# A change to a kernel

A Trainium2 kernel in Tile for eight cores. Each change is traced through the code before it is run; then its result is given, and at the end why.

## The inputs

From the reference program:

~~~python
D_MODEL = 1024
BATCH = 1
SEQ = 1024
DEPTH = 1
D_MIX = D_MODEL
D_RWKV = D_MIX // 2
D_S5 = D_MIX - D_RWKV
RWKV_HEAD = 64
N_RWKV_HEADS = D_RWKV // RWKV_HEAD
LORA_W = 64
LORA_A = 64
LORA_G = 128
S5_CH = 16
N_S5_GROUPS = D_S5 // S5_CH
S5_STATE = 64
D_FF = ((8 * D_MODEL // 3 + 255) // 256) * 256
D_SHIFT = 3 * D_RWKV + LORA_W + LORA_A + LORA_G
D_IN = D_SHIFT + D_S5
NORM_EPS = 1e-6
LNX_EPS = 64e-5
DT_MIN = 1e-3
DT_MAX = 1e-1
kernel_name = "hybrid_rwkv7_s5_adaln_block"
~~~

The reference program's inputs, by name, type and shape, before any split over the cores:

~~~text
x: bfloat16 [1, 1024, 1024]
c: bfloat16 [1, 1024]
w_ada: bfloat16 [1, 1024, 6144]
b_ada: bfloat16 [1, 6144]
w_in: bfloat16 [1, 1024, 2304]
mu_shift: bfloat16 [1, 1792]
rw_w0: bfloat16 [1, 512]
rw_w2: bfloat16 [1, 64, 512]
rw_a0: bfloat16 [1, 512]
rw_a2: bfloat16 [1, 64, 512]
rw_g2: bfloat16 [1, 128, 512]
rw_k_k: bfloat16 [1, 512]
rw_k_a: bfloat16 [1, 512]
rw_r_k: bfloat16 [1, 8, 64]
rw_lnx_w: bfloat16 [1, 512]
rw_lnx_b: bfloat16 [1, 512]
s5_a_re: bfloat16 [1, 32, 64]
s5_a_im: bfloat16 [1, 32, 64]
s5_log_dt: bfloat16 [1, 32]
s5_b_re: bfloat16 [1, 32, 64, 16]
s5_b_im: bfloat16 [1, 32, 64, 16]
s5_c_re: bfloat16 [1, 32, 16, 64]
s5_c_im: bfloat16 [1, 32, 16, 64]
s5_d: bfloat16 [1, 32, 16]
s5_w_glu: bfloat16 [1, 512, 512]
s5_b_glu: bfloat16 [1, 512]
s5_gain: bfloat16 [1, 512]
w_out: bfloat16 [1, 1024, 1024]
ffn_w_gate: bfloat16 [1, 1024, 2816]
ffn_w_up: bfloat16 [1, 1024, 2816]
ffn_w_down: bfloat16 [1, 2816, 1024]
final_gain: bfloat16 [1024]
~~~

## The kernel

This version passes the check below. Parts that the changes do not touch are left out, as marked.

~~~python
import math
from contextlib import ExitStack
import numpy as np
import concourse.bass as bass
import concourse.tile as tile
from concourse import mybir
from concourse.kernels.custom_comms.mesh import (
    tile_mesh_allgather_device,
    tile_mesh_alltoall_device,
)
F32, BF = mybir.dt.float32, mybir.dt.bfloat16
AF = mybir.ActivationFunctionType
OP = mybir.AluOpType
AX = mybir.AxisListType
C8 = ("core_a", "core_b", "hbm")
GROUPS = [list(range(8))]
C0 = 0.5 * math.exp(-0.5)
INV2PI = 1.0 / (2.0 * math.pi)
MAGIC = 12582912.0
D, T, FF, NF = 1024, 1024, 2816, 22
NI = 152
NCB, NCF = NI + 1920, 536
def tables(nc):
    p = np.arange(128)[:, None]
    s = p % 64
    q = np.arange(128)[None, :]
    t = np.arange(64)[None, :]
    cb = np.zeros((128, NCB), np.float32)
    cb[:, 0:128] = np.eye(128)
    cb[0:32, 128:132] = (p % 4 == np.arange(4))[0:32]
    cb[0:64, 132:140] = (p % 8 == np.arange(8))[0:64]
    cb[0:4, 140:144] = 0.125 * np.eye(4)
    cb[0:8, 144:152] = 0.125 * np.eye(8)
    c = cb[:, NI:]
    c[0:64, 1856:1920] = np.eye(64) - 1.0 / 64
    c[:, 0:64] = s == t
    for m in range(4):
        c[:, 64 + 64 * m:128 + 64 * m] = (t > s) if m % 2 == 0 else (t >= s)
    c[:, 320:384] = t < s
    blk = lambda j: (s >> j) == (t >> j)
    for j in range(6):
        c[:, 384 + 64 * j:448 + 64 * j] = blk(j + 1) & ~blk(j)
    for g in range(4):
        for k in range(16):
            c[64 + 16 * g + k, 768 + 240 * g + 112 + k] = 1.0
    for j in range(128):
        c[j % 16, 1728 + j] = 1.0
    cf = np.zeros((128, NCF), np.float32)
    same = (p // 64) == (q // 64)
    cf[:, 0:128] = -C0 * (same & (q >= p))
    cf[:, 128:256] = -C0 * (same & (q > p))
    cf[:, 256:384] = -C0 * (same & (q < p))
    cf[0:64, 384] = -C0
    cf[64:128, 385] = -C0
    cf[:, 386] = -C0 * (s[:, 0] + 1)
    cf[:, 387] = C0 * (s[:, 0] + 1)
    cf[:, 388] = -C0 * s[:, 0]
    cf[:, 389] = C0 * (s[:, 0] - 63)
    cf[:, 390] = -64 * C0
    cf[:, 391:400] = np.arange(9)
    cf[:, 400:408] = np.arange(7, -1, -1)
    cf[:, 408:536] = np.arange(1, 129)
    cb = np.ascontiguousarray(cb.astype(mybir.dt.np(BF)))
    return nc.inline_tensor(cb, name="const_bf"), nc.inline_tensor(cf, name="const_f32")
def input_shard_spec():
    v = (None, C8)
    return {
        "c": v, "w_ada": (None, C8, None),
        "rw_w0": v, "rw_a0": v, "rw_k_k": v, "rw_k_a": v, "rw_lnx_w": v, "rw_lnx_b": v,
        "rw_r_k": (None, C8, None),
        "rw_w2": (None, None, C8), "rw_a2": (None, None, C8), "rw_g2": (None, None, C8),
        "s5_a_re": (None, C8, None), "s5_a_im": (None, C8, None), "s5_log_dt": v,
        "s5_b_re": (None, C8, None, None), "s5_b_im": (None, C8, None, None),
        "s5_c_re": (None, C8, None, None), "s5_c_im": (None, C8, None, None),
        "s5_d": (None, C8, None),
    }
def kernel(tc, ins, outs):
    nc = tc.nc
    out = outs[0]
    V, A, G, PE, SP = nc.vector, nc.scalar, nc.gpsimd, nc.tensor, nc.sync
    es = ExitStack()
    with es:
        P = es.enter_context(tc.tile_pool(name="persist", bufs=1))
        M_es = es.enter_context(ExitStack())
        M = M_es.enter_context(tc.tile_pool(name="mid", bufs=1))
        pss = es.enter_context(tc.tile_pool(name="ps", bufs=2, space=bass.MemoryType.PSUM))
        def sm(name, shape, dt=F32, tag="sm"):
            return pss.tile(shape, dt, name=name, tag=tag, bufs=2 if tag == "sm" else 3)
        def pt(shape, dt, name):
            return P.tile(shape, dt, name=name)
        def mm(o, l, r, start=True, stop=True):
            return PE.matmul(o, lhsT=l, rhs=r, start=start, stop=stop, skip_group_check=True)
        def tt(e, o, a, b, op):
            return e.tensor_tensor(out=o, in0=a, in1=b, op=op)
        def stt(e, o, a, s, b, op0, op1, **kw):
            return e.scalar_tensor_tensor(out=o, in0=a, scalar=s, in1=b, op0=op0, op1=op1, **kw)
        def ts(e, o, a, s1, s2=None, op0=OP.mult, op1=None):
            if op1 is None:
                return e.tensor_scalar(out=o, in0=a, scalar1=s1, scalar2=None, op0=op0)
            return e.tensor_scalar(out=o, in0=a, scalar1=s1, scalar2=s2, op0=op0, op1=op1)
        def after(a, b):
            tc.add_manual_dep(a.ins, b.ins.name, mybir.DependencyInfo(
                mybir.DependencyClass.NoSync, mybir.DependencyReason.DATA), reason="order")
        pid = SP.partition_id()
        F_es = es.enter_context(ExitStack())
        F = F_es.enter_context(tc.tile_pool(name="ffnw", bufs=1, side="right"))
        FB = 9
        wgate = F.tile([128, 8, FB * 128], BF, name="wgate")
        wup = F.tile([128, 8, FB * 128], BF, name="wup")
        E_es = es.enter_context(ExitStack())
        E = E_es.enter_context(tc.tile_pool(name="early", bufs=1, side="right"))
        def mt(shape, dt, name):
            return M.tile(shape, dt, name=name)
        def et(shape, dt, name):
            return E.tile(shape, dt, name=name)
        c_bf = et([128, 1], BF, "c_bf")
        SP.dma_start(out=c_bf[:], in_=ins["c"][0, :].rearrange("(p o) -> p o", o=1))
        wada = E.tile([128, 6144], BF, name="wada")
        SP.dma_start(out=wada[:, 0:2048], in_=ins["w_ada"][0, :, 0:2048])
        bada1 = E.tile([4, 512], BF, name="bada1")
        A.dma_start(out=bada1[:], in_=ins["b_ada"][0, 0:2048].rearrange("(b f) -> b f", f=512))
        cb_d, cf_d = tables(nc)
        idt = pt([128, NI], BF, "idt")
        A.dma_start(out=idt[:], in_=cb_d[:, 0:NI])
        ident = idt[:, 0:128]
        sel4, sel8 = idt[0:32, 128:132], idt[0:64, 132:140]
        ei4, ei8 = idt[0:4, 140:144], idt[0:8, 144:152]
        xb = E.tile([128, 8, D], BF, name="xb", tag="xb")
        for i in range(4):
            SP.dma_start(out=xb[:, 2 * i:2 * i + 2, :],
                         in_=ins["x"][0, 256 * i:256 * i + 256, :].rearrange("(n p) d -> p n d", p=128))
        spar = mt([128, 3, 2], BF, "spar")
        for n, k in enumerate(["s5_a_re", "s5_a_im"]):
            G.dma_start(out=spar[:, n, :], in_=ins[k][0].rearrange("(q h) p -> (h p) q", h=2))
        for h in range(2):
            G.dma_start(out=spar[h * 64:(h + 1) * 64, 2, :],
                        in_=ins["s5_log_dt"][0:1, :].rearrange("o (q h) -> o h q", h=2)[:, h, :].to_broadcast([64, 2]))
        sb = mt([128, 2, 2, 16], BF, "sb")
        for n, k in enumerate(["s5_b_re", "s5_b_im"]):
            G.dma_start(out=sb[:, n], in_=ins[k][0].rearrange("(q h) p c -> (h p) q c", h=2))
        scn = mt([64, 2, 2, 64], BF, "scn")
        for n, k in enumerate(["s5_c_re", "s5_c_im"]):
            G.dma_start(out=scn[:, n], in_=ins[k][0].rearrange("g c p -> (g c) p").unsqueeze(1).to_broadcast([64, 2, 64]))
        sd = mt([16, 4], BF, "sd")
        A.dma_start(out=sd[:], in_=ins["s5_d"][0].rearrange("g c -> c g"))
        mu = et([128, 4], BF, "mu")
        V.memset(mu[:], 0.0)
        c4 = et([128, 16], BF, "c4")
        c8 = et([128, 64], BF, "c8")
        V.memset(c4[:], 0.0)
        V.memset(c8[:], 0.0)
        A.activation(c4[:, 0:16:5], c_bf[:].to_broadcast([128, 4]), AF.Silu)
        A.activation(c8[:, 0:64:9], c_bf[:].to_broadcast([128, 8]), AF.Silu)
        ada1 = E.tile([4, 512], BF, name="ada1")
        ada2 = E.tile([8, 512], BF, name="ada2")
        adaG1 = E.tile([32, 512], BF, name="adaG1")
        adaG2 = M.tile([64, 512], BF, name="adaG2")
        pa = sm("pa", [128, 512], F32, "rb")
        for b in range(4):
            mm(pa[0:4, :], c4[:, 4 * b:4 * b + 4], wada[:, b * 512:(b + 1) * 512], b == 0, False)
        mm(pa[0:4, :], ei4, bada1[:], False, True)
        with tc.high_priority():
            A.copy(out=ada1[:], in_=pa[0:4, :])
            A.copy(out=mu[0:1, 0:1], in_=ada1[0:1, 0:1])
        tile_mesh_allgather_device(tc, adaG1[:], ada1[:], "R p f -> S (R p) f", replica_groups=GROUPS)
        mus = ins["mu_shift"][0, :].rearrange("(p o) -> p o", o=1)
        SP.dma_start(out=mu[0:64, 0:1], in_=mus[bass.ds(pid * 64, 64), :])
        SP.dma_start(out=mu[64:128, 0:1], in_=mus[bass.ds(pid * 64 + 512, 64), :])
        SP.dma_start(out=mu[0:64, 1:2], in_=mus[bass.ds(pid * 64 + 1024, 64), :])
        SP.dma_start(out=mu[:, 2:4], in_=ins["mu_shift"][0, 1536:1792].rearrange("(n p) -> p n", p=128))
        win = E.tile([128, 8, 512], BF, name="win", tag="win")
        w_in = ins["w_in"][0].rearrange("(n p) c -> p n c", p=128)
        SP.dma_start(out=win[:, :, 256:512], in_=w_in[:, :, 1536:1792])
        for n in range(3):
            SP.dma_start(out=win[:, :, n * 64:(n + 1) * 64], in_=w_in[:, :, bass.ds(pid * 64 + n * 512, 64)])
        SP.dma_start(out=win[:, :, 192:256], in_=w_in[:, :, bass.ds(pid * 64 + 1792, 64)])
        cf_t = mt([128, NCF], F32, "cf_t")
        SP.dma_start(out=cf_t[:], in_=cf_d[:, :])
        cb_t = mt([128, NCB - NI], BF, "cb_t")
        SP.dma_start(out=cb_t[:], in_=cb_d[:, NI:NCB])
        SP.dma_start(out=wada[:, 2048:6144], in_=ins["w_ada"][0, :, 2048:6144])
        bada2 = E.tile([8, 512], BF, name="bada2")
        SP.dma_start(out=bada2[:], in_=ins["b_ada"][0, 2048:6144].rearrange("(b f) -> b f", f=512))
        w2a2 = mt([128, 128], BF, "w2a2")
        V.memset(w2a2[:], 0.0)
        SP.dma_start(out=w2a2[0:64, 0:64], in_=ins["rw_w2"][0])
        SP.dma_start(out=w2a2[64:128, 64:128], in_=ins["rw_a2"][0])
        w0a0 = mt([1, 128], BF, "w0a0")
        SP.dma_start(out=w0a0[:, 0:64], in_=ins["rw_w0"][:, :])
        SP.dma_start(out=w0a0[:, 64:128], in_=ins["rw_a0"][:, :])
        g2 = mt([128, 64], BF, "g2")
        SP.dma_start(out=g2[:], in_=ins["rw_g2"][0])
        vec5 = mt([128, 5, 64], BF, "vec5")
        for n, k in enumerate(["rw_k_k", "rw_k_a", "rw_lnx_w", "rw_lnx_b"]):
            SP.dma_start(out=vec5[:, n, :], in_=ins[k][0:1, :].to_broadcast([128, 64]))
        SP.dma_start(out=vec5[:, 4, :], in_=ins["rw_r_k"][0].to_broadcast([128, 64]))
        KK, KA, LNW, LNB, RK = (vec5[:, n:n + 1, :] for n in range(5))
        KAn = mt([128, 1, 64], BF, "KAn")
        ones1 = pt([1, 128], BF, "ones1")
# ... lines 200 to 208 left out
        cen = cb_t[:, 1856:1920]
        tris = [cf_t[:, k * 128:(k + 1) * 128] for k in range(3)]
        chind = cf_t[:, 384:386]
        bias = cf_t[:, 386:391]
        t17 = cf_t[:, 391:408]
        tk = cf_t[:, 408:536]
        hT = E.tile([128, 8, T], BF, name="hT")
        ss = et([128, 8], F32, "ss")
        rs = et([128, 8], F32, "rs")
        sq = E.tile([128, D], BF, name="sq")
        sq2 = E.tile([128, D], BF, name="sq2")
        for i in range(8):
            if i % 2 == 0:
                A.activation(sq[:], xb[:, i, :], AF.Square, accum_out=ss[:, i:i + 1])
            else:
                last_sq = stt(V, sq2[:], xb[:, i, :], 1.0, xb[:, i, :], OP.mult, OP.mult, accum_out=ss[:, i:i + 1])
                sl = slice(i - 1, i + 1)
                ts(G, rs[:, sl], ss[:, sl], 1.0 / D, 1e-6, OP.mult, OP.add)
                tt(G, rs[:, sl], rs[:, sl], nhalf[:, sl], OP.pow)
                for i2 in (i - 1, i):
                    xn = E.tile([128, D], BF, name="xn", tag="xn", bufs=2)
                    last_xn = ts(V, xn[:], xb[:, i2, :], rs[:, i2:i2 + 1])
                    px = sm("px", [128, 8, 128], BF, "ra")
                    for d in range(8):
                        last_px = PE.transpose(px[:, d, :], xn[:, d * 128:(d + 1) * 128], ident)
                    e_ = hT[:, :, i2 * 128:(i2 + 1) * 128]
                    if i2 % 2 == 0:
                        A.copy(out=e_, in_=px[:])
                    else:
                        V.tensor_copy(out=e_, in_=px[:])
        sp32 = mt([128, 3, 2], F32, "sp32")
        after(V.tensor_copy(out=sp32[:], in_=spar[:]), last_sq)
        are, aim = sp32[:, 0, :], sp32[:, 1, :]
        dt_ = et([128, 2], F32, "dt_")
# ... lines 243 to 246 left out
        stt(V, cyc[:], dt_[:], INV2PI, aim, OP.mult, OP.mult)
        def frac(e, o, i, add, tmp):
            ts(e, o, i, add, None, OP.add)
            ts(e, tmp, o, MAGIC, -MAGIC, OP.add, OP.add)
            tt(e, o, o, tmp, OP.subtract)
# ... lines 252 to 276 left out
        pw9 = mt([128, 2, 2, 17], F32, "pw9")
        A.activation(pw9[:], ph9[:], AF.Sin, scale=2 * math.pi)
        A.activation(rot[:], rot[:], AF.Sin, scale=2 * math.pi)
        for r in range(2):
            tt(V, pw9[:, r], pw9[:, r], mag[:], OP.mult)
        V.tensor_copy(out=r8[:].unsqueeze(2), in_=mag[:, :, 8:9])
        pm = sm("pm", [128, 16], F32, "rb")
        for k in range(4):
            mm(pm[:, k:16:4], adaG1[:, k * 128:(k + 1) * 128], sel4)
        modm = et([128, 8], F32, "modm")
        shb = et([128, 8], BF, "shb")
        A.copy(out=shb[:], in_=pm[:, 0:8])
        ts(V, modm[:], pm[:, 8:16], 1.0, None, OP.add)
        wins = E.tile([128, 8, 512], BF, name="wins")
        for d in range(8):
            if d % 4 == 3:
                A.activation(wins[:, d, :], win[:, d, :], AF.Identity, scale=modm[:, d:d + 1])
            else:
                ts(V, wins[:, d, :], win[:, d, :], modm[:, d:d + 1])
        mu32 = et([128, 2, 4], F32, "mu32")
        after(V.tensor_copy(out=mu32[:, 0, :], in_=mu[:]), last_xn)
        after(ts(V, KAn[:], KA, -1.0), last_xn)
        ts(V, mu32[:, 1, :], mu[:], -1.0, 1.0, OP.mult, OP.add)
        pzb = sm("pzb", [128, 4], F32, "rb")
        for n in range(4):
            for d in range(8):
                mm(pzb[:, n:n + 1], win[:, d, n * 128:(n + 1) * 128], shb[:, d:d + 1], d == 0, d == 7)
        zbias = et([128, 2, 4], F32, "zbias")
        V.tensor_copy(out=zbias[:, 0, :], in_=pzb[:])
        tt(V, zbias[:, 1, :], zbias[:, 0, :], mu32[:, 0, :], OP.mult)
        zza = pt([128, 4, 128], BF, "zza")
        ya = pt([128, 4, 128], BF, "ya")
        zt = {n: mt([128, T], BF, "z%d" % n) for n in range(4)}
        zl = et([128, 4], F32, "zl")
        def project(h, order):
            for n in order:
                pz = sm("pz", [128, 512], F32, "ra" if h == 0 else "rb")
                c_ = slice(h * 512, (h + 1) * 512)
                t1 = E.tile([128, 512], F32, name="t1", tag="t1", bufs=2)
                for d in range(8):
                    mm(pz[:], wins[:, d, n * 128:(n + 1) * 128], hT[:, d, c_], d == 0, d == 7)
                A.activation(t1[:], pz[:], AF.Identity, scale=mu32[:, 1, n:n + 1], bias=zbias[:, 0, n:n + 1])
                if h == 0:
                    tt(V, zt[n][:, 0:1], t1[:, 0:1], zbias[:, 1, n:n + 1], OP.subtract)
                    V.tensor_copy(out=zl[:, n:n + 1], in_=pz[:, 511:512])
                else:
                    stt(V, zt[n][:, 512:513], zl[:, n:n + 1], mu32[:, 0, n:n + 1], t1[:, 0:1], OP.mult, OP.add)
                stt(V, zt[n][:, h * 512 + 1:h * 512 + 512], pz[:, 0:511], mu32[:, 0, n:n + 1], t1[:, 1:512], OP.mult, OP.add)
        zA, zB, zC, zD = zt[0], zt[1], zt[2], zt[3]
        project(0, [1])
        project(1, [1])
        project(0, [2, 0, 3])
        pa2 = sm("pa2", [128, 512], F32, "rb")
        for b in range(8):
            mm(pa2[0:8, :], c8[:, 8 * b:8 * b + 8], wada[:, (b + 4) * 512:(b + 5) * 512], b == 0, False)
        mm(pa2[0:8, :], ei8, bada2[:], False, True)
        A.copy(out=ada2[:], in_=pa2[0:8, :])
        tile_mesh_allgather_device(tc, adaG2[:], ada2[:], "R p f -> S (R p) f", replica_groups=GROUPS)
        TA = mt([128, 4, 8, 64], BF, "TA")
        BH = mt([128, 8, 64], BF, "BH")
        KH = mt([128, 8, 64], BF, "KH")
        rkv = mt([128, 8, 192], BF, "rkv")
        vc = mt([128, 8, 64], BF, "vc")
        DC = mt([128, 16], F32, "DC")
        LG = mt([128, 8, 64], BF, "LG")
        BG = mt([128, 8, 64], F32, "BG")
        ys = pt([64, T], BF, "ys")
        first = [True]
        def wt(hf, shape, dt, name):
            return (M if hf == 0 and first[0] else M2).tile(shape, dt, name=name, tag=name + str(hf))
        def b64(a):
            return a.unsqueeze(2).to_broadcast([128, 4, 64])
        def rwkv(hf):
            i0 = hf * 4
            def rm(name, shape, dt=F32):
                return sm(name, shape, dt, "ra" if hf == 0 else "rb")
            c_ = slice(hf * 512, (hf + 1) * 512)
# ... lines 354 to 448 left out
            LM = wt(hf, [128, 4, 64], BF, "LM")
# ... lines 450 to 464 left out
            CH = [(i, c) for i in range(4) for c in range(2)]
# ... lines 466 to 471 left out
            Q = wt(hf, [128, 4, 64], BF, "Q")
# ... lines 473 to 479 left out
            for j in range(1, 6):
                yield
                O = wt(hf, [128, 4, 64], BF, "O%d" % j)
# ... lines 483 to 500 left out
                Q = Qn
# ... lines 502 to 535 left out
            for i, c in CH:
# ... lines 537 to 539 left out
                stp = M2.tile([128, 64], F32, name="stp", tag="stp%d" % hf, bufs=2)
# ... lines 541 to 562 left out
        ha, hb = rwkv(0), rwkv(1)
# ... lines 564 to 569 left out
        V.reciprocal(out=cf[:, 0], in_=cf[:, 0])
# ... lines 571 to 590 left out
        V.tensor_copy(out=bbh[:], in_=bb[:])
# ... lines 592 to 595 left out
        cc = et([128, 2, 2, 16], F32, "cc")
# ... lines 597 to 636 left out
        V.tensor_copy(out=pbT[:], in_=pp[:].rearrange("p (r q) f -> p r q f", r=2))
        mg = mt([128, 4, 128], BF, "mg")
        G.memset(mg[:], 0.0)
        sd32 = et([16, 4], F32, "sd32")
        V.tensor_copy(out=sd32[:], in_=sd[:])
        kb = et([16, 4, 128], BF, "kb")
        pks = [sm("pkA", [16, 2, 128]), sm("pkB", [16, 2, 128])]
        for g in range(4):
            q, h = g // 2, g % 2
            hs = slice(h * 64, (h + 1) * 64)
            for r in range(2):
                mm(pks[h][:, q, :], bbh[hs, r, q, :], capad[hs, q, r, 0:8, :].rearrange("p a c -> p (a c)"), r == 0, r == 1)
        for h in range(2):
            A.copy(out=kb[:, h:4:2, :], in_=pks[h][:])
            for q in range(2):
                g = 2 * q + h
                stt(V, kb[:, g, 0:16], ident[0:16, 0:16], sd32[:, g:g + 1], pks[h][:, q, 0:16], OP.mult, OP.add)
        for j in range(8):
            last_mg = SP.dma_start(out=mg[j * 16:(j + 1) * 16, :, j * 16:128], in_=kb[:, :, 0:128 - j * 16])
        s5w = E.tile([128, 4096], F32, name="s5w", tag="xb")
        s5b = E.tile([128, 4096], BF, name="s5b", tag="win")
        ug = s5b[:, 0:512].rearrange("p (g k) -> p g k", g=4)
        pu = sm("pu", [128, 4, 128])
        uv = zB[64:128, :].rearrange("p (k j) -> p j k", j=8)
        for g in range(4):
            for j in range(8):
                mm(pu[:, g, :], sel[64:128, g, 112 - 16 * j:240 - 16 * j], uv[:, j, :], j == 0, j == 7)
        A.copy(out=ug, in_=pu[:])
        pw_ = sm("pw_", [128, 2, 2, 128])
        for g in range(4):
            q, h = g // 2, g % 2
            for r in range(2):
                mm(pw_[h * 64:(h + 1) * 64, r, q, :], pbT[:, r, q, h * 64:(h + 1) * 64], ug[:, g, :])
        sa = s5w[:, 0:1024].rearrange("p (a q k) -> p a q k", a=4, q=2)
        wv = s5w[:, 1024:1536].rearrange("p (a q k) -> p a q k", a=2, q=2)
        co, si = rot[:, 0], rot[:, 1]
# ... lines 673 to 677 left out
        tt(G, wv[:, 1], sa[:, 2], sa[:, 3], OP.subtract)
        sc_ = s5w[:, 1536:2048].rearrange("p (a q k) -> p a q k", a=2, q=2)
        for r in range(2):
            for q in range(2):
                V.tensor_tensor_scan(out=sc_[:, r, q, :], data0=r8[:, q:q + 1].to_broadcast([128, 128]),
                                     data1=wv[:, r, q, :], initial=0.0, op0=OP.mult, op1=OP.add)
        sst = s5b[:, 512:1028].rearrange("p (a q k) -> p a q k", a=2, q=2)
        G.memset(sst[:, :, :, 0:1], 0.0)
        tt(V, sa[:, 0], sc_[:, 0], co, OP.mult)
        tt(G, sa[:, 1], sc_[:, 1], si, OP.mult)
        tt(V, sa[:, 2], sc_[:, 1], co, OP.mult)
        tt(G, sa[:, 3], sc_[:, 0], si, OP.mult)
        tt(V, sst[:, 0, :, 1:129], sa[:, 0], sa[:, 1], OP.subtract)
        tt(V, sst[:, 1, :, 1:129], sa[:, 2], sa[:, 3], OP.add)
        pys = [sm("py0", [128, 2, 128]), sm("py1", [128, 2, 128])]
        for g in range(4):
            q, h = g // 2, g % 2
            hs = slice(h * 64, (h + 1) * 64)
            mm(pys[h][:, q, :], ug[:, g, :], mg[:, g, :], True, False)
            for r in range(2):
                mm(pys[h][:, q, :], sst[hs, r, q, 0:128], capad[hs, q, r, 1:9, :].rearrange("p a c -> p (a c)"), False, r == 1)
        zz = s5b[:, 1028:1540].rearrange("p (j c) -> p j c", j=8)
        yb = s5w[:, 2048:2560].rearrange("p (a q k) -> p a q k", a=2, q=2)
        for h in range(2):
            A.copy(out=yb[:, h], in_=pys[h][:])
        gl = sa[:, 0:2]
        tt(G, gl, yb, yb, OP.mult)
        ts(G, gl, gl, 0.044715, 1.0, OP.mult, OP.add)
        tt(G, gl, gl, yb, OP.mult)
        A.activation(gl, gl, AF.Tanh, scale=math.sqrt(2.0 / math.pi))
        ts(G, gl, gl, 0.5, 0.5, OP.mult, OP.add)
        for h in range(2):
            tt(G, zz.rearrange("p j (q h c) -> p h q j c", q=2, h=2)[:, h], gl[:, h].rearrange("p q (j c) -> p q j c", j=8),
               yb[:, h].rearrange("p q (j c) -> p q j c", j=8), OP.mult)
        pzz = sm("pzz", [64, 8, 128], BF)
        for j in range(8):
            PE.transpose(pzz[:, j, :], zz[:, j, :], ident)
        zzs = s5b[0:64, 1540:2564]
        A.copy(out=zzs.rearrange("p (k j) -> p j k", j=8), in_=pzz)
        tile_mesh_alltoall_device(tc, zza[:], zzs.rearrange("p (s f) -> p s f", s=8), "R (Q P) S F -> S (R P) Q F", sizes={"Q": 4},
                                  replica_groups=GROUPS)
        project(1, [2, 0, 3])
        wglu = pt([128, 4, 512], BF, "wglu")
        wo1 = pt([128, 4, D], BF, "wo1")
        for b in range(8):
            SP.dma_start(out=wglu[b * 16:(b + 1) * 16], in_=ins["s5_w_glu"][0, b * 64:(b + 1) * 64, :].rearrange("(a p) c -> p a c", p=16))
            SP.dma_start(out=wo1[b * 16:(b + 1) * 16], in_=ins["w_out"][0, b * 64:(b + 1) * 64, :].rearrange("(a p) c -> p a c", p=16))
        wo2 = pt([128, 4, D], BF, "wo2")
        SP.dma_start(out=wo2[:], in_=ins["w_out"][0, 512:1024, :].rearrange("(n p) c -> p n c", p=128))
        bglu = pt([1, 512], BF, "bglu")
        SP.dma_start(out=bglu[:], in_=ins["s5_b_glu"][:, :])
        gain = pt([128, 512], BF, "gain")
        SP.dma_start(out=gain[:], in_=ins["s5_gain"][0:1, :].to_broadcast([128, 512]))
        fgain = pt([128, D], BF, "fgain")
        SP.dma_start(out=fgain[:], in_=ins["final_gain"].rearrange("(o d) -> o d", o=1).to_broadcast([128, D]))
        xres = pt([128, D], BF, "xres")
        SP.dma_start(out=xres[:], in_=ins["x"][0, bass.ds(pid * 128, 128), :])
        E_es.close()
        gsrc = ins["ffn_w_gate"][0].rearrange("(n p) c -> p n c", p=128)
        usrc = ins["ffn_w_up"][0].rearrange("(n p) c -> p n c", p=128)
        for f in range(3):
            c_ = slice(f * 384, f * 384 + 384)
            after(SP.dma_start(out=wgate[:, :, c_], in_=gsrc[:, :, c_]), last_mg)
            after(SP.dma_start(out=wup[:, :, c_], in_=usrc[:, :, c_]), last_mg)
        M2 = M_es.enter_context(tc.tile_pool(name="mid2", bufs=1, reuse_waits="tile"))
        def m2t(shape, dt, name):
            return M2.tile(shape, dt, name=name)
        CT = m2t([128, 4, 4, 128], BF, "CT")
        AM = m2t([128, 8, 4, 64], BF, "AM")
        AkV = m2t([128, 8, 64], BF, "AkV")
        WZ = m2t([128, 8, 128], BF, "WZ")
        Hs = m2t([64, 16, 128], BF, "Hs")
        Gs = m2t([128, 16, 64], BF, "Gs")
        RH = m2t([128, 8, 64], BF, "RH")
        S = m2t([128, 17, 64], BF, "S")
        V.memset(S[:, 0, :], 0.0)
        yo = m2t([128, 8, 64], BF, "yo")
        modf = pt([128, 2, 8], F32, "modf")
        pm2 = sm("pm2", [128, 16])
        for k in range(4):
            mm(pm2[:, k:16:4], adaG2[:, k * 128:(k + 1) * 128], sel8[:, 2:6])
        A.copy(out=modf[:, 0, :], in_=pm2[:, 0:8])
        ts(V, modf[:, 1, :], pm2[:, 8:16], 1.0, None, OP.add)
        gm = pt([128, 2, D], BF, "gm")
        for n in range(2):
            for h in range(2):
                pg_ = sm("pg_", [128, 512])
                b = 6 * n + h
                mm(pg_[:], sel8[:, b:b + 1].to_broadcast([64, 128]), adaG2[:])
                A.copy(out=gm[:, n, h * 512:(h + 1) * 512], in_=pg_[:])
        next(hb)
        next(ha)
        next(hb)
        for _ in range(2):
            next(ha)
            next(hb)
        for _ in range(4):
            next(ha)
            next(hb)
        pzt = sm("pzt", [128, 512], BF)
        pzv = pzt[:].rearrange("t (r a p) -> t a r p", r=8, a=4)
        for a in range(4):
            PE.transpose(pzv[:, a], zza[:, a, :], ident)
        ztm = m2t([128, 512], BF, "ztm")
        V.tensor_copy(out=ztm[:], in_=pzt[:])
        pgl = sm("pgl", [128, 512])
        mm(pgl[:], ones1[:], bglu[:], True, False)
        for r in range(4):
            mm(pgl[:], zza[:, r, :], wglu[:, r, :], False, r == 3)
        sg = m2t([128, 512], F32, "sg")
        A.activation(sg[:], pgl[:], AF.Tanh, scale=0.5)
        stt(V, sg[:], sg[:], 1.0, ztm[:], OP.add, OP.mult)
        s5s = m2t([128, 4], F32, "s5s")
        sj = m2t([128, 512], BF, "sj")
        A.activation(sj[:], sg[:], AF.Square, scale=0.5, accum_out=s5s[:, 0:1])
        ts(G, s5s[:, 1:2], s5s[:, 0:1], 1.0 / 512, 1e-6, OP.mult, OP.add)
        tt(G, s5s[:, 2:3], s5s[:, 1:2], nhalf[:, 0:1], OP.pow)
        ts(G, s5s[:, 3:4], s5s[:, 2:3], 0.5)
        so = m2t([128, 512], BF, "so")
        stt(V, so[:], sg[:], s5s[:, 3:4], gain[:], OP.mult, OP.mult)
        pst = sm("pst", [128, 4, 128], BF)
        for r in range(4):
            PE.transpose(pst[:, r, :], so[:, r * 128:(r + 1) * 128], ident)
        sT = m2t([128, 4, 128], BF, "sT")
        V.tensor_copy(out=sT[:], in_=pst[:])
        pmx = [sm("pmx0", [128, 512]), sm("pmx1", [128, 512])]
        for h in range(2):
            c_ = slice(h * 512, (h + 1) * 512)
            for r in range(4):
                mm(pmx[h][:], sT[:, r, :], wo2[:, r, c_], r == 0, False)
        next(ha)
        next(hb)
        next(ha)
        for _ in ha:
            pass
        for _ in hb:
            pass
        tile_mesh_alltoall_device(tc, ya[:], ys[:].rearrange("p (s f) -> p s f", s=8), "R (Q P) S F -> S (R P) Q F", sizes={"Q": 4},
                                  replica_groups=GROUPS)
        M_es.close()
        L = es.enter_context(tc.tile_pool(name="late", bufs=1, reuse_waits="tile"))
        lt = lambda shape, dt, name: L.tile(shape, dt, name=name, tag=name)
        wg2 = L.tile([128, 8, (NF - FB) * 128], BF, name="wg2")
        wu2 = L.tile([128, 8, (NF - FB) * 128], BF, name="wu2")
        for t_ in (wg2, wu2):
            A.copy(out=t_[0:1, 0, 0:1], in_=ys[0:1, T - 1:T])
        for lo, hi in ((FB, 13), (13, 18), (18, NF)):
            sl = slice((lo - FB) * 128, (hi - FB) * 128)
            SP.dma_start(out=wg2[:, :, sl], in_=gsrc[:, :, lo * 128:hi * 128])
            SP.dma_start(out=wu2[:, :, sl], in_=usrc[:, :, lo * 128:hi * 128])
        wdn = L.tile([128, NF, D], BF, name="wdn")
# ... lines 829 to 839 left out
        xn2 = lt([128, D], BF, "xn2")
        def rms(o, a):
            tt(G, st2[:, o:o + 1], st2[:, a:a + 1], st2[:, a + 1:a + 2], OP.add)
            ts(G, st2[:, o:o + 1], st2[:, o:o + 1], 1.0 / D, 1e-6, OP.mult, OP.add)
            tt(G, st2[:, o:o + 1], st2[:, o:o + 1], nhalf[:, 0:1], OP.pow)
# ... lines 845 to 862 left out
        for f in range(6):
# ... lines 864 to 866 left out
            for k in range(nf):
                wg_, fo = (wgate, f * 4 + k) if f * 4 + k < FB else (wg2, f * 4 + k - FB)
                fc = slice(fo * 128, (fo + 1) * 128)
                for d in range(8):
                    mm(pgt[:, k, :], wg_[:, d, fc], h2[:, d, :], d == 0, d == 7)
            for k in range(nf):
                wu_, fo = (wup, f * 4 + k) if f * 4 + k < FB else (wu2, f * 4 + k - FB)
                fc = slice(fo * 128, (fo + 1) * 128)
                for d in range(8):
                    mm(pup[:, k, :], wu_[:, d, fc], h2[:, d, :], d == 0, d == 7)
            sl_ = L.tile([128, 4, 128], F32, name="sl_", tag="sl_", bufs=2)
            A.activation(sl_[:, 0:nf], pgt[:, 0:nf], AF.Silu)
            tt(V, ac[:, f * 4:f * 4 + nf, :], sl_[:, 0:nf], pup[:, 0:nf], OP.mult)
        F_es.close()
        X = es.enter_context(tc.tile_pool(name="xo", bufs=1, side="right", reuse_waits="tile"))
        x3 = X.tile([128, D], F32, name="x3")
        xg = X.tile([128, D], F32, name="xg")
        st3 = X.tile([128, 8], F32, name="st3")
        xo = X.tile([128, D], BF, name="xo")
        for qd in range(4):
            c_ = slice(qd * 256, (qd + 1) * 256)
            pdn = sm("pdn", [128, 256], F32, ("ra", "rb")[qd % 2])
            for f in range(NF):
                mm(pdn[:], ac[:, f, :], wdn[:, f, c_], f == 0, f == NF - 1)
            tt(V, x3[:, c_], pdn[:], gm[:, 1, c_], OP.mult)
            tt(V, x3[:, c_], x3[:, c_], x2[:, c_], OP.add)
            A.activation(junk[:, c_], x3[:, c_], AF.Square, accum_out=st3[:, qd:qd + 1])
            tt(G, xg[:, c_], x3[:, c_], fgain[:, c_], OP.mult)
        V.tensor_reduce(out=st3[:, 4:5], in_=st3[:, 0:4], axis=AX.X, op=OP.add)
        ts(G, st3[:, 5:6], st3[:, 4:5], 1.0 / D, 1e-6, OP.mult, OP.add)
        tt(G, st3[:, 6:7], st3[:, 5:6], nhalf[:, 0:1], OP.pow)
        ts(V, xo[:, 0:640], xg[:, 0:640], st3[:, 6:7])
        A.activation(xo[:, 640:1024], xg[:, 640:1024], AF.Identity, scale=st3[:, 6:7])
        xall = X.tile([128, 8, D], BF, name="xall")
        tile_mesh_allgather_device(tc, xall[:], xo[:], "R p f -> S p R f", replica_groups=GROUPS)
        SP.dma_start(out=out[0].rearrange("(r p) d -> p r d", p=128), in_=xall[:])
~~~

## The check

Each version is built for the chip and then run in the instruction-level simulator with its race detector on. The run must end, and the outputs must be finite and agree with the reference within bounds. A version can fail by a data race, a semaphore race, a deadlock, NaN or inf, wrong values, a read of memory that it has not written, or a refusal by the build. The simulator fills memory that was never written with NaN and refuses most reads of bytes that still belong to an earlier tile. Tile gives a tile its slot at its first write; tiles of one tag take their slots in the order in which the code first writes them, while other ready work may be reordered; a deadlock over slots is found when the kernel is built.

## Change 1, to the kernel above

~~~diff
--- before.py
+++ after.py
@@ -4,6 +4,7 @@
 import concourse.bass as bass
 import concourse.tile as tile
 from concourse import mybir
+from concourse.libnrt import PhysicalAddress, get_dma_mask_from_physical, logical_to_physical_core_id
 from concourse.kernels.custom_comms.mesh import (
     tile_mesh_allgather_device,
     tile_mesh_alltoall_device,
@@ -113,11 +114,23 @@
             return M.tile(shape, dt, name=name)
         def et(shape, dt, name):
             return E.tile(shape, dt, name=name)
+        wada = E.tile([128, 6144], BF, name="wada")
+        ada1 = E.tile([4, 512], BF, name="ada1")
+        ada2 = E.tile([8, 512], BF, name="ada2")
+        adaG1 = E.tile([32, 512], BF, name="adaG1")
+        bada1 = E.tile([4, 512], BF, name="bada1")
+        bada2 = E.tile([8, 512], BF, name="bada2")
+        sq = E.tile([128, D], BF, name="sq")
+        sq2 = E.tile([128, D], BF, name="sq2")
+        xns = [E.tile([128, D], BF, name="xn%d" % i) for i in range(2)]
+        hT = E.tile([128, 8, T], BF, name="hT")
+        wins = E.tile([128, 8, 512], BF, name="wins")
+        t1s = [E.tile([128, 512], F32, name="t1%d" % i) for i in range(2)]
+        xb = E.tile([128, 8, D], BF, name="xb")
+        win = E.tile([128, 8, 512], BF, name="win")
         c_bf = et([128, 1], BF, "c_bf")
         SP.dma_start(out=c_bf[:], in_=ins["c"][0, :].rearrange("(p o) -> p o", o=1))
-        wada = E.tile([128, 6144], BF, name="wada")
         SP.dma_start(out=wada[:, 0:2048], in_=ins["w_ada"][0, :, 0:2048])
-        bada1 = E.tile([4, 512], BF, name="bada1")
         A.dma_start(out=bada1[:], in_=ins["b_ada"][0, 0:2048].rearrange("(b f) -> b f", f=512))
         cb_d, cf_d = tables(nc)
         idt = pt([128, NI], BF, "idt")
@@ -125,7 +138,6 @@
         ident = idt[:, 0:128]
         sel4, sel8 = idt[0:32, 128:132], idt[0:64, 132:140]
         ei4, ei8 = idt[0:4, 140:144], idt[0:8, 144:152]
-        xb = E.tile([128, 8, D], BF, name="xb", tag="xb")
         for i in range(4):
             SP.dma_start(out=xb[:, 2 * i:2 * i + 2, :],
                          in_=ins["x"][0, 256 * i:256 * i + 256, :].rearrange("(n p) d -> p n d", p=128))
@@ -151,9 +163,6 @@
         V.memset(c8[:], 0.0)
         A.activation(c4[:, 0:16:5], c_bf[:].to_broadcast([128, 4]), AF.Silu)
         A.activation(c8[:, 0:64:9], c_bf[:].to_broadcast([128, 8]), AF.Silu)
-        ada1 = E.tile([4, 512], BF, name="ada1")
-        ada2 = E.tile([8, 512], BF, name="ada2")
-        adaG1 = E.tile([32, 512], BF, name="adaG1")
         adaG2 = M.tile([64, 512], BF, name="adaG2")
         pa = sm("pa", [128, 512], F32, "rb")
         for b in range(4):
@@ -168,7 +177,6 @@
         SP.dma_start(out=mu[64:128, 0:1], in_=mus[bass.ds(pid * 64 + 512, 64), :])
         SP.dma_start(out=mu[0:64, 1:2], in_=mus[bass.ds(pid * 64 + 1024, 64), :])
         SP.dma_start(out=mu[:, 2:4], in_=ins["mu_shift"][0, 1536:1792].rearrange("(n p) -> p n", p=128))
-        win = E.tile([128, 8, 512], BF, name="win", tag="win")
         w_in = ins["w_in"][0].rearrange("(n p) c -> p n c", p=128)
         SP.dma_start(out=win[:, :, 256:512], in_=w_in[:, :, 1536:1792])
         for n in range(3):
@@ -179,7 +187,6 @@
         cb_t = mt([128, NCB - NI], BF, "cb_t")
         SP.dma_start(out=cb_t[:], in_=cb_d[:, NI:NCB])
         SP.dma_start(out=wada[:, 2048:6144], in_=ins["w_ada"][0, :, 2048:6144])
-        bada2 = E.tile([8, 512], BF, name="bada2")
         SP.dma_start(out=bada2[:], in_=ins["b_ada"][0, 2048:6144].rearrange("(b f) -> b f", f=512))
         w2a2 = mt([128, 128], BF, "w2a2")
         V.memset(w2a2[:], 0.0)
@@ -212,11 +219,8 @@
         bias = cf_t[:, 386:391]
         t17 = cf_t[:, 391:408]
         tk = cf_t[:, 408:536]
-        hT = E.tile([128, 8, T], BF, name="hT")
         ss = et([128, 8], F32, "ss")
         rs = et([128, 8], F32, "rs")
-        sq = E.tile([128, D], BF, name="sq")
-        sq2 = E.tile([128, D], BF, name="sq2")
         for i in range(8):
             if i % 2 == 0:
                 A.activation(sq[:], xb[:, i, :], AF.Square, accum_out=ss[:, i:i + 1])
@@ -226,7 +230,7 @@
                 ts(G, rs[:, sl], ss[:, sl], 1.0 / D, 1e-6, OP.mult, OP.add)
                 tt(G, rs[:, sl], rs[:, sl], nhalf[:, sl], OP.pow)
                 for i2 in (i - 1, i):
-                    xn = E.tile([128, D], BF, name="xn", tag="xn", bufs=2)
+                    xn = xns[i2 % 2]
                     last_xn = ts(V, xn[:], xb[:, i2, :], rs[:, i2:i2 + 1])
                     px = sm("px", [128, 8, 128], BF, "ra")
                     for d in range(8):
@@ -287,7 +291,6 @@
         shb = et([128, 8], BF, "shb")
         A.copy(out=shb[:], in_=pm[:, 0:8])
         ts(V, modm[:], pm[:, 8:16], 1.0, None, OP.add)
-        wins = E.tile([128, 8, 512], BF, name="wins")
         for d in range(8):
             if d % 4 == 3:
                 A.activation(wins[:, d, :], win[:, d, :], AF.Identity, scale=modm[:, d:d + 1])
@@ -308,11 +311,13 @@
         ya = pt([128, 4, 128], BF, "ya")
         zt = {n: mt([128, T], BF, "z%d" % n) for n in range(4)}
         zl = et([128, 4], F32, "zl")
+        tn = [0]
         def project(h, order):
             for n in order:
                 pz = sm("pz", [128, 512], F32, "ra" if h == 0 else "rb")
                 c_ = slice(h * 512, (h + 1) * 512)
-                t1 = E.tile([128, 512], F32, name="t1", tag="t1", bufs=2)
+                t1 = t1s[tn[0] % 2]
+                tn[0] += 1
                 for d in range(8):
                     mm(pz[:], wins[:, d, n * 128:(n + 1) * 128], hT[:, d, c_], d == 0, d == 7)
                 A.activation(t1[:], pz[:], AF.Identity, scale=mu32[:, 1, n:n + 1], bias=zbias[:, 0, n:n + 1])
@@ -326,6 +331,17 @@
         project(0, [1])
         project(1, [1])
         project(0, [2, 0, 3])
+        wglu = pt([128, 4, 512], BF, "wglu")
+        wo1 = pt([128, 4, D], BF, "wo1")
+        for b in range(8):
+            SP.dma_start(out=wglu[b * 16:(b + 1) * 16], in_=ins["s5_w_glu"][0, b * 64:(b + 1) * 64, :].rearrange("(a p) c -> p a c", p=16))
+            SP.dma_start(out=wo1[b * 16:(b + 1) * 16], in_=ins["w_out"][0, b * 64:(b + 1) * 64, :].rearrange("(a p) c -> p a c", p=16))
+        gsrc = ins["ffn_w_gate"][0].rearrange("(n p) c -> p n c", p=128)
+        usrc = ins["ffn_w_up"][0].rearrange("(n p) c -> p n c", p=128)
+        for f in range(2):
+            c_ = slice(f * 384, f * 384 + 384)
+            SP.dma_start(out=wgate[:, :, c_], in_=gsrc[:, :, c_])
+            last_f = SP.dma_start(out=wup[:, :, c_], in_=usrc[:, :, c_])
         pa2 = sm("pa2", [128, 512], F32, "rb")
         for b in range(8):
             mm(pa2[0:8, :], c8[:, 8 * b:8 * b + 8], wada[:, (b + 4) * 512:(b + 5) * 512], b == 0, False)
@@ -652,9 +668,41 @@
                 g = 2 * q + h
                 stt(V, kb[:, g, 0:16], ident[0:16, 0:16], sd32[:, g:g + 1], pks[h][:, q, 0:16], OP.mult, OP.add)
         for j in range(8):
-            last_mg = SP.dma_start(out=mg[j * 16:(j + 1) * 16, :, j * 16:128], in_=kb[:, :, 0:128 - j * 16])
-        s5w = E.tile([128, 4096], F32, name="s5w", tag="xb")
-        s5b = E.tile([128, 4096], BF, name="s5b", tag="win")
+            mgd = SP.dma_start(out=mg[j * 16:(j + 1) * 16, :, j * 16:128], in_=kb[:, :, 0:128 - j * 16])
+            if j == 0:
+                after(mgd, last_f)
+        project(1, [2, 0, 3])
+        wo2 = pt([128, 4, D], BF, "wo2")
+        SP.dma_start(out=wo2[:], in_=ins["w_out"][0, 512:1024, :].rearrange("(n p) c -> p n c", p=128))
+        bglu = pt([1, 512], BF, "bglu")
+        SP.dma_start(out=bglu[:], in_=ins["s5_b_glu"][:, :])
+        gain = pt([128, 512], BF, "gain")
+        SP.dma_start(out=gain[:], in_=ins["s5_gain"][0:1, :].to_broadcast([128, 512]))
+        fgain = pt([128, D], BF, "fgain")
+        SP.dma_start(out=fgain[:], in_=ins["final_gain"].rearrange("(o d) -> o d", o=1).to_broadcast([128, D]))
+        xres = pt([128, D], BF, "xres")
+        SP.dma_start(out=xres[:], in_=ins["x"][0, bass.ds(pid * 128, 128), :])
+        c_ = slice(768, 1152)
+        for t_, src in ((wgate, gsrc), (wup, usrc)):
+            SP.dma_start(out=t_[:, :, c_], in_=src[:, :, c_])
+        E_es.close()
+        M2 = M_es.enter_context(tc.tile_pool(name="mid2", bufs=1, reuse_waits="tile"))
+        def m2t(shape, dt, name):
+            return M2.tile(shape, dt, name=name)
+        CT = m2t([128, 4, 4, 128], BF, "CT")
+        AM = m2t([128, 8, 4, 64], BF, "AM")
+        AkV = m2t([128, 8, 64], BF, "AkV")
+        s5w = m2t([128, 2560], F32, "s5w")
+        s5b = m2t([128, 2564], BF, "s5b")
+        WZ = m2t([128, 8, 128], BF, "WZ")
+        Hs = m2t([64, 16, 128], BF, "Hs")
+        Gs = m2t([128, 16, 64], BF, "Gs")
+        RH = m2t([128, 8, 64], BF, "RH")
+        S = m2t([128, 17, 64], BF, "S")
+        V.memset(S[:, 0, :], 0.0)
+        yo = m2t([128, 8, 64], BF, "yo")
+        next(ha)
+        next(hb)
         ug = s5b[:, 0:512].rearrange("p (g k) -> p g k", g=4)
         pu = sm("pu", [128, 4, 128])
         uv = zB[64:128, :].rearrange("p (k j) -> p j k", j=8)
@@ -689,6 +737,11 @@
         tt(G, sa[:, 3], sc_[:, 0], si, OP.mult)
         tt(V, sst[:, 0, :, 1:129], sa[:, 0], sa[:, 1], OP.subtract)
         tt(V, sst[:, 1, :, 1:129], sa[:, 2], sa[:, 3], OP.add)
+        next(ha)
+        next(hb)
+        next(ha)
+        next(ha)
+        next(hb)
         pys = [sm("py0", [128, 2, 128]), sm("py1", [128, 2, 128])]
         for g in range(4):
             q, h = g // 2, g % 2
@@ -716,42 +769,14 @@
         A.copy(out=zzs.rearrange("p (k j) -> p j k", j=8), in_=pzz)
         tile_mesh_alltoall_device(tc, zza[:], zzs.rearrange("p (s f) -> p s f", s=8), "R (Q P) S F -> S (R P) Q F", sizes={"Q": 4},
                                   replica_groups=GROUPS)
-        project(1, [2, 0, 3])
-        wglu = pt([128, 4, 512], BF, "wglu")
-        wo1 = pt([128, 4, D], BF, "wo1")
-        for b in range(8):
-            SP.dma_start(out=wglu[b * 16:(b + 1) * 16], in_=ins["s5_w_glu"][0, b * 64:(b + 1) * 64, :].rearrange("(a p) c -> p a c", p=16))
-            SP.dma_start(out=wo1[b * 16:(b + 1) * 16], in_=ins["w_out"][0, b * 64:(b + 1) * 64, :].rearrange("(a p) c -> p a c", p=16))
-        wo2 = pt([128, 4, D], BF, "wo2")
-        SP.dma_start(out=wo2[:], in_=ins["w_out"][0, 512:1024, :].rearrange("(n p) c -> p n c", p=128))
-        bglu = pt([1, 512], BF, "bglu")
-        SP.dma_start(out=bglu[:], in_=ins["s5_b_glu"][:, :])
-        gain = pt([128, 512], BF, "gain")
-        SP.dma_start(out=gain[:], in_=ins["s5_gain"][0:1, :].to_broadcast([128, 512]))
-        fgain = pt([128, D], BF, "fgain")
-        SP.dma_start(out=fgain[:], in_=ins["final_gain"].rearrange("(o d) -> o d", o=1).to_broadcast([128, D]))
-        xres = pt([128, D], BF, "xres")
-        SP.dma_start(out=xres[:], in_=ins["x"][0, bass.ds(pid * 128, 128), :])
-        E_es.close()
-        gsrc = ins["ffn_w_gate"][0].rearrange("(n p) c -> p n c", p=128)
-        usrc = ins["ffn_w_up"][0].rearrange("(n p) c -> p n c", p=128)
-        for f in range(3):
-            c_ = slice(f * 384, f * 384 + 384)
-            after(SP.dma_start(out=wgate[:, :, c_], in_=gsrc[:, :, c_]), last_mg)
-            after(SP.dma_start(out=wup[:, :, c_], in_=usrc[:, :, c_]), last_mg)
-        M2 = M_es.enter_context(tc.tile_pool(name="mid2", bufs=1, reuse_waits="tile"))
-        def m2t(shape, dt, name):
-            return M2.tile(shape, dt, name=name)
-        CT = m2t([128, 4, 4, 128], BF, "CT")
-        AM = m2t([128, 8, 4, 64], BF, "AM")
-        AkV = m2t([128, 8, 64], BF, "AkV")
-        WZ = m2t([128, 8, 128], BF, "WZ")
-        Hs = m2t([64, 16, 128], BF, "Hs")
-        Gs = m2t([128, 16, 64], BF, "Gs")
-        RH = m2t([128, 8, 64], BF, "RH")
-        S = m2t([128, 17, 64], BF, "S")
-        V.memset(S[:, 0, :], 0.0)
-        yo = m2t([128, 8, 64], BF, "yo")
+        next(ha)
+        next(hb)
+        next(ha)
+        next(hb)
+        next(ha)
+        next(hb)
+        next(ha)
+        next(hb)
         modf = pt([128, 2, 8], F32, "modf")
         pm2 = sm("pm2", [128, 16])
         for k in range(4):
@@ -767,13 +792,6 @@
                 A.copy(out=gm[:, n, h * 512:(h + 1) * 512], in_=pg_[:])
         next(hb)
         next(ha)
-        next(hb)
-        for _ in range(2):
-            next(ha)
-            next(hb)
-        for _ in range(4):
-            next(ha)
-            next(hb)
         pzt = sm("pzt", [128, 512], BF)
         pzv = pzt[:].rearrange("t (r a p) -> t a r p", r=8, a=4)
         for a in range(4):
@@ -781,9 +799,11 @@
         ztm = m2t([128, 512], BF, "ztm")
         V.tensor_copy(out=ztm[:], in_=pzt[:])
         pgl = sm("pgl", [128, 512])
-        mm(pgl[:], ones1[:], bglu[:], True, False)
-        for r in range(4):
-            mm(pgl[:], zza[:, r, :], wglu[:, r, :], False, r == 3)
+        for h in range(2):
+            c_ = slice(h * 256, (h + 1) * 256)
+            mm(pgl[:, c_], ones1[:], bglu[:, c_], True, False)
+            for r in range(4):
+                mm(pgl[:, c_], zza[:, r, :], wglu[:, r, c_], False, r == 3)
         sg = m2t([128, 512], F32, "sg")
         A.activation(sg[:], pgl[:], AF.Tanh, scale=0.5)
         stt(V, sg[:], sg[:], 1.0, ztm[:], OP.add, OP.mult)
@@ -802,12 +822,11 @@
         V.tensor_copy(out=sT[:], in_=pst[:])
         pmx = [sm("pmx0", [128, 512]), sm("pmx1", [128, 512])]
         for h in range(2):
-            c_ = slice(h * 512, (h + 1) * 512)
-            for r in range(4):
-                mm(pmx[h][:], sT[:, r, :], wo2[:, r, c_], r == 0, False)
-        next(ha)
+            for h2_ in range(2):
+                c_ = slice(h * 512 + h2_ * 256, h * 512 + h2_ * 256 + 256)
+                for r in range(4):
+                    mm(pmx[h][:, h2_ * 256:h2_ * 256 + 256], sT[:, r, :], wo2[:, r, c_], r == 0, False)
         next(hb)
-        next(ha)
         for _ in ha:
             pass
         for _ in hb:
@@ -898,5 +917,16 @@
         ts(V, xo[:, 0:640], xg[:, 0:640], st3[:, 6:7])
         A.activation(xo[:, 640:1024], xg[:, 640:1024], AF.Identity, scale=st3[:, 6:7])
         xall = X.tile([128, 8, D], BF, name="xall")
-        tile_mesh_allgather_device(tc, xall[:], xo[:], "R p f -> S p R f", replica_groups=GROUPS)
+        phys = lambda arm, r: logical_to_physical_core_id(arm.logical - arm.logical % 8 + r, arm.node_id_4)
+        with tc.collective(replica_groups=GROUPS, shared_outs=[xall[:]], sems=1) as cc:
+            (recv,) = cc.sems
+            for arm in tc.SwitchCoreId([mybir.EngineType.Pool]):
+                me = arm.logical % 8
+                dst = phys(arm, 0)
+                pa_ = PhysicalAddress.from_phys(dst, node_id=arm.node_id_4)
+                cc.remote_dma(xall[:, me, :], xo[:], remote_sem=recv, pid=pa_.pnc, routing_id=pa_.rid,
+                              dma_engine_mask=get_dma_mask_from_physical(arm.pa.phys, dst))
+                if me == 0:
+                    cc.wait_inc(recv, sum(get_dma_mask_from_physical(phys(arm, r), dst).bit_count() for r in range(8)),
+                                acquire=[xall[:]])
         SP.dma_start(out=out[0].rearrange("(r p) d -> p r d", p=128), in_=xall[:])
~~~

### Trace

1. The diff, hunk by hunk.
- Import: `PhysicalAddress`, `get_dma_mask_from_physical`, `logical_to_physical_core_id`.
- Pool E: `wada` to `win` are named at the top. `xn` and `t1` become the pairs `xns` and `t1s`. Tags "xb" and "win" are dropped.
- `xns[i2 % 2]` and `t1s[tn[0] % 2]` replace the `bufs=2` tiles.
- `wglu`, `wo1` and two of three `wgate`/`wup` chunks are loaded after `project(0, [2, 0, 3])`. The first `mg` DMA gets `after(mgd, last_f)`.
- `project(1, [2, 0, 3])`, the remaining loads, `E_es.close()` and the opening of M2 move before `ug`. `s5w` [128,2560] F32 and `s5b` [128,2564] BF become M2 tiles.
- The `next(ha)`/`next(hb)` calls are redistributed.
- `pgl` and `pmx[0..1]` are computed in 256-column halves.
- The last allgather becomes `cc.remote_dma` of `xo` into `xall[:, me, :]` of core 0, with the semaphore `recv` waited on only for `me == 0`.

2. Rotating buffers. `xns` is indexed by i2 = 0,1,2,...,7, so slots go 0,1,0,...,1. `tn` counts `project` trips 0..7 (1 + 1 + 3 + 3): slots 0,1,0,1,0,1,0,1. Could trip 2 overwrite `t1s[0]` while trip 0 still reads it? Both trips name the same tile, and Tile tracks WAR on tile accesses, so the write waits for the reader. Closed.

3. Weight loads. Chunks f=0,1 cover columns 0:384 and 384:768, and the later chunk covers 768:1152 = FB·128. Each of `wgate` and `wup` is therefore filled exactly. `gsrc` and `usrc` are defined before use and still exist for the `wg2`/`wu2` loads. `after(mgd, last_f)` points from a later trace instruction back to an earlier SP DMA, with no edge back. Closed.

4. `s5w` and `s5b`. Views of `s5w` are 0:1024, 1024:1536, 1536:2048 and 2048:2560, ending at its size. Views of `s5b` are 0:512, 512:1028, 1028:1540 and 1540:2564, also ending at its size. `sst` reads columns 0:128; column 0 comes from `G.memset` and 1:129 from the two `tt(V, sst...)` lines. Every read has a writer. The growth of M2 is 10240 + 5128 = 15368 B per partition, beside the closing of E, whose `wada`, `xb` and `hT` alone take 45056 B. The complete total cannot be formed from the printed lines.

5. E closing earlier. After it the S5 lines read `rot`, `r8`, `capad`, `pbT`, `mg` and `sel`. `mg` is an `mt` tile. The allocations of `rot`, `r8`, `capad`, `pbT` and `sel` are left out, so this stays open without a finding. `kb` and `sd32` are last used before the close. All `project` uses of `hT`, `wins`, `mu32` and `zl` also come before it.

6. Generator counts. Before, the printed calls after the M2 opening give ha 1+2+4+2 = 9 and hb 1+1+2+4+1 = 9. After: ha 1+3+4+1 = 9, hb 1+2+4+1+1 = 9. Neither can run out earlier than before. Could hb now read a state that ha has not produced? Before, hb's ninth step preceded ha's ninth; now it follows it, and ha is again drained before hb. For printed PSUM use inside the generators, `rm` takes "ra" for ha and "rb" for hb, while `pu`, `pw_` and `pys` use "sm". The bodies are left out, but no printed line contradicts the order.

7. `pgl` halves. h=0 writes columns 0:256 with start=True, then four adds. h=1 starts in columns 256:512 of the same 2 KiB bank. The Trainium skill's PSUM page says the start flag clears the written bits of the whole bank over the quadrants written, not just the addressed columns. Does the h=0 group need its bits again? Its last matmul, r == 3, came before. Data is not cleared, and `A.activation(sg[:], pgl[:]...)` reads data. Closed.

8. `pmx` halves. `mm(pmx[h][:, h2_ * 256:h2_ * 256 + 256], sT[:, r, :], wo2[:, r, c_], r == 0, False)`. First trip h=0: h2_=0, r=0 has start=True and sets bits in columns 0:256; r=1..3 add. Then h2_=1, r=0 has start=True in the same bank and the same four quadrants. That clears the bits of columns 0:256 too, then sets 256:512. After r=3, columns 0:256 hold the `wo2` partial sum with clear bits, and 256:512 hold theirs with set bits. Last trip h=1 leaves `pmx[1]` in the same state.

9. Is the group in step 8 closed as in step 7? Every matmul there has stop=False, and no printed line reads `pmx` afterwards; `wo1` and `ya`, the other half of the output projection, have no printed consumer either. The continuation lies in left-out lines. If, as stop=False announces, they add `ya`·`wo1` with start=False, that matmul overwrites columns 0:256 where the bits are clear. The S5 half of the mix would then vanish from output columns 0:256 and 512:768. Before the change, one start covered all 512 columns, so bits stayed set. This points to finite wrong values, subject to the unseen lines.

10. The final gather. `dst = phys(arm, 0)` does not depend on `me`. Core `me` sends its `xo` to `xall[:, me, :]` of core 0. On core 0, slices 0..7 are all written, and its wait totals the mask bit counts of the eight senders with `acquire=[xall[:]]`. `SP.dma_start(out=out[0]..., in_=xall[:])` there has writers for all eight slices.

11. The same line on cores 1 to 7. It stands outside `SwitchCoreId` and any `me == 0` test, so every core runs it. Who writes `xall` on core 3? Its arm writes core 0's memory, and no sender uses dst 3. No memset or local copy of `xall` is printed either. The removed allgather ("R p f -> S p R f") supplied all eight slices on every core. Could `shared_outs=[xall[:]]` supply data? It names the shared destination; the data comes only from `cc.remote_dma`. Those arms also have no `wait_inc`, but a wait would not add bytes.

12. What core 3 reads. X is opened on the right side after `F_es.close()`. Its tiles total 4096+4096+32+2048+16384 = 26656 B before padding, against 36864 B of `wgate` and `wup` released there. `xall` thus plausibly lies on bytes of the FFN weights, which on core 3 no one has overwritten under the name `xall`. If a claim refills them, they are NaN instead. Either way the output DMA reads 16384 B per partition that this core's `xall` never received.

13. Weighing. The read of `xall` on cores 1 to 7 follows from printed lines, on every schedule, and is met while running. The `pmx` bit clearing (step 8) would show only in the comparison of outputs and depends on left-out continuations. If the read on the other cores were tolerated and only core 0's output compared, wrong values would remain. The forecast is a refused read of unwritten or stale bytes, with wrong values second.

Verdict before the run: it reads memory that it has not written, or goes out of bounds (chance of passing: 8 in 100).

### Result

The version read memory that it had not written, or went out of bounds.

~~~text
concourse.bass_interp.WorkerFailure: Worker process crashed during simulation: 3 (exit code 1), 8 (exit code 1)
Worker 3 raised RuntimeError: Attempt to read data for sbuf tensor xall_2412 (id: 242) accessed memory that's potentially conflicting with
- wup_109 (line 110, id: 7)
(The other workers' errors are in this exception's `raised`, and on stderr.)
~~~

## Trying a fix

Step 11 found this: `xall_2412` on worker 3 is the `xall` that only core 0 receives, and `wup_109` holds the released bytes of step 12. The output store must therefore run on core 0 alone. Step 8's second `pmx` start, likely harmful to the left-out accumulation, is mended too.

~~~diff
--- before.py
+++ after.py
@@ -826,5 +826,5 @@
                 c_ = slice(h * 512 + h2_ * 256, h * 512 + h2_ * 256 + 256)
                 for r in range(4):
-                    mm(pmx[h][:, h2_ * 256:h2_ * 256 + 256], sT[:, r, :], wo2[:, r, c_], r == 0, False)
+                    mm(pmx[h][:, h2_ * 256:h2_ * 256 + 256], sT[:, r, :], wo2[:, r, c_], r == 0 and h2_ == 0, False)
         next(hb)
         for _ in ha:
@@ -930,3 +930,5 @@
                     cc.wait_inc(recv, sum(get_dma_mask_from_physical(phys(arm, r), dst).bit_count() for r in range(8)),
                                 acquire=[xall[:]])
-        SP.dma_start(out=out[0].rearrange("(r p) d -> p r d", p=128), in_=xall[:])
+        for arm in tc.SwitchCoreId([mybir.EngineType.Pool]):
+            if arm.logical % 8 == 0:
+                G.dma_start(out=out[0].rearrange("(r p) d -> p r d", p=128), in_=xall[:])
~~~

Only core 0 now reads `xall`, after `recv` has its announced total; no space or count is added. One start per `pmx` bank clears both halves, so the second half overwrites and all 512 columns keep their bits. The main risk is that the outputs of cores 1 to 7, now never written, are compared too. Arm-local stores in a second switch are a smaller risk. Chance of passing: 62 in 100.

The patched version passed the check.

The run confirms that the read on the seven other cores was the fault and that the check accepts their `out` unwritten; the patched version was not run on a chip. The patch cures it; the change had already dropped the gathered result on those seven cores, and they now store nothing. The cause's "must therefore run on core 0 alone" is too strong: sending to every core would also do. The `pmx` hunk, resting on left-out lines, was not tested alone and is not proven.

## Why change 1 failed

The deciding rule comes from the stated check: most reads of bytes that still belong to an earlier tile are refused, the output DMA's read of `xall` among them. It holds on each core separately, so a write into core 0's `xall` does nothing for the other seven. Before the change the allgather delivered all eight slices on every core, which made the unconditional store sound.

On a chip no such refusal is stated: those cores would copy leftover weight bytes into their own `out`, while core 0 has its eight slices. Whether that harms depends on whether anyone uses the other cores' outputs, which is not printed.

The trace in hindsight. The forecast before the first run was right. Steps 10 to 12 decided it and hold. Step 9's remark that `wo1` and `ya` have no printed consumer holds: in print `wo1` is only loaded and `ya` is only the alltoall's destination, so what follows on `pmx` rests on left-out lines. Step 8's second fault, the second start clearing the bits of columns 0:256, follows the PSUM page; the patched version has one start per bank, so lacks it. Its effect in the failing version was not seen, because that run ended before any output was compared. Steps 5 and 6 rested on left-out lines.

To carry over. When an allgather is replaced by sends to a single core, check every later read of the destination tile on the cores that receive nothing, and who first writes those bytes there.
